# A change to a kernel

A Trainium2 kernel in Tile for eight cores. Each change is traced through the code before it is run; then its result is given, and at the end why.

## The inputs

From the reference program:

~~~python
D_MODEL = 2048
BATCH = 1
SEQ = 512
DEPTH = 1
RW_HEADS = 16
RW_HEAD = 64
RW_DIM = RW_HEADS * RW_HEAD
DECAY_LORA = 96
ICLR_LORA = 96
GATE_LORA = 256
GN_EPS = 64e-5
ATT_HEADS = 16
ATT_KV_HEADS = 4
ATT_GROUP = ATT_HEADS // ATT_KV_HEADS
ATT_HEAD = 64
ATT_Q_DIM = ATT_HEADS * ATT_HEAD
ATT_KV_DIM = ATT_KV_HEADS * ATT_HEAD
WINDOW = 128
BLOCK = 128
D_FF = 5632
CONV_W = 3
RMS_EPS = 1e-6
NEG_BIG = -1e30
RW_SHIFT_COLS = 3 * RW_DIM + DECAY_LORA + ICLR_LORA + GATE_LORA
ATT_COLS = ATT_Q_DIM + 2 * ATT_KV_DIM
GATE_COLS = 2 * D_MODEL
IN_COLS = RW_SHIFT_COLS + ATT_COLS + GATE_COLS
kernel_name = "hybrid_rwkv7_swa_gated_convffn"
_drawn_inputs = setup_float32
def setup_float32(seed: int = 0) -> dict:
    key = jax.random.key(0)
    ks = jax.random.split(key, 26)
    f32 = jnp.float32
    L = DEPTH
    nrm = lambda k, shape, s: jax.random.normal(k, shape, f32) * s
    return {
        "x": nrm(ks[0], (BATCH, SEQ, D_MODEL), 1.0),
        "norm1_g": 1.0 + nrm(ks[1], (L, D_MODEL), 0.02),
        "w_in": nrm(ks[2], (L, D_MODEL, IN_COLS), D_MODEL ** -0.5),
        "rw_mu": jax.random.uniform(ks[3], (L, RW_SHIFT_COLS), f32),
        "rw_w0": jax.random.uniform(ks[4], (L, RW_DIM), f32, -6.0, -1.0),
        "rw_w2": nrm(ks[5], (L, DECAY_LORA, RW_DIM), 0.1 * DECAY_LORA ** -0.5),
        "rw_a0": nrm(ks[6], (L, RW_DIM), 0.5),
        "rw_a2": nrm(ks[7], (L, ICLR_LORA, RW_DIM), ICLR_LORA ** -0.5),
        "rw_g2": nrm(ks[8], (L, GATE_LORA, RW_DIM), GATE_LORA ** -0.5),
        "rw_k_k": 0.85 + nrm(ks[9], (L, RW_DIM), 0.02),
        "rw_k_a": 1.0 + nrm(ks[10], (L, RW_DIM), 0.02),
        "rw_r_k": nrm(ks[11], (L, RW_HEADS, RW_HEAD), 0.1),
        "rw_gn_w": 1.0 + nrm(ks[12], (L, RW_DIM), 0.02),
        "rw_gn_b": nrm(ks[13], (L, RW_DIM), 0.02),
        "q_norm_g": 1.0 + nrm(ks[14], (L, ATT_HEAD), 0.02),
        "k_norm_g": 1.0 + nrm(ks[15], (L, ATT_HEAD), 0.02),
        "attn_sinks": nrm(ks[16], (L, ATT_HEADS), 0.5),
        "w_branch": nrm(ks[17], (L, RW_DIM + ATT_Q_DIM, D_MODEL), RW_DIM ** -0.5),
        "w_out": nrm(ks[18], (L, D_MODEL, D_MODEL), D_MODEL ** -0.5),
        "norm2_g": 1.0 + nrm(ks[19], (L, D_MODEL), 0.02),
        "w_up": nrm(ks[20], (L, D_MODEL, 2 * D_FF), D_MODEL ** -0.5),
        "conv_w": nrm(ks[21], (L, CONV_W, 2 * D_FF), CONV_W ** -0.5),
        "conv_b": nrm(ks[22], (L, 2 * D_FF), 0.02),
        "w_down": nrm(ks[23], (L, D_FF, D_MODEL), D_FF ** -0.5),
    }
def setup_float32(seed=0):
    import zlib
    import numpy as np
    out = dict(_drawn_inputs(seed))
    spreads = {}
    factors = {'norm1_g': 4.031,
     'rw_w2': 64.0,
     'rw_k_k': 200.0,
     'rw_k_a': 8.0,
     'rw_gn_w': 200.0,
     'rw_gn_b': 200.0,
     'q_norm_g': 200.0,
     'k_norm_g': 200.0,
     'attn_sinks': 31.4,
     'norm2_g': 32.272,
     'conv_b': 32.296}
    for name, (base, spread) in spreads.items():
        noise = np.random.default_rng([zlib.crc32(name.encode()), seed]).standard_normal(out[name].shape)
        drawn = base * np.exp(spread * noise) if base else spread * noise
        out[name] = __import__('jax').numpy.asarray(drawn.astype(out[name].dtype))
    for name, factor in factors.items():
        out[name] = (out[name] * factor).astype(out[name].dtype)
    return out
def setup_inputs():
    return {k: jnp.asarray(v).astype(jnp.bfloat16) for k, v in setup_float32(0).items()}
~~~

## The kernel

This version passes the check below. Parts that the changes do not touch are left out, as marked.

~~~python
import math
import numpy as np
import ml_dtypes
import concourse.bass as bass
from concourse import mybir
BF = mybir.dt.bfloat16
F32 = mybir.dt.float32
ALU = mybir.AluOpType
ACT = mybir.ActivationFunctionType
AX = mybir.AxisListType
G8 = [list(range(8))]
CORES = ("core_a", "core_b", "hbm")
NEG = -1e30
T = 512
HT = 256
LN_C = -0.5 * math.exp(-0.5)
def input_shard_spec():
    last2 = (None, CORES)
    last3 = (None, None, CORES)
    mid3 = (None, CORES, None)
    return {
        "w_branch": last3, "w_out": last3, "w_down": last3,
        "rw_w0": last2, "rw_a0": last2, "rw_k_k": last2, "rw_k_a": last2,
        "rw_gn_w": last2, "rw_gn_b": last2, "rw_r_k": mid3,
        "rw_w2": last3, "rw_a2": last3, "rw_g2": last3,
        "attn_sinks": last2, "norm2_g": last2,
    }
def _consts():
    p = np.arange(128)
    same = (p[:, None] // 64) == (p[None, :] // 64)
    eye = np.eye(128)
    strict_t = (same & (p[:, None] < p[None, :])).astype(float)
    incl_t = (same & (p[:, None] <= p[None, :])).astype(float)
    strict = strict_t.T
    blk = same.astype(float)
    cb = np.concatenate(
        [eye, strict_t, incl_t, strict_t, incl_t, strict, blk, blk / 64.0, eye - blk / 64.0, np.ones((128, 128)), blk[:, [0, 64]]],
        axis=1,
    ).astype(ml_dtypes.bfloat16)
    d = (128 + p[:, None] - np.arange(256)[None, :]).astype(np.float32)
    ok = (d >= 0) & (d < 128)
    slopes = np.exp2(-8.0 * np.arange(1, 17, dtype=np.float32) / 16).astype(np.float32)
    al = np.where(ok[None], -slopes[:, None, None] * d[None], np.float32(NEG)).astype(np.float32)
    al = al.reshape(8, 2, 128, 256).transpose(0, 2, 1, 3).reshape(8 * 128, 512).copy()
    return cb, al, eye.astype(np.float32)
def kernel(tc, ins, outs):
    nc = tc.nc
    V, S, P, TE, SY = nc.vector, nc.scalar, nc.gpsimd, nc.tensor, nc.sync
    pid = SY.partition_id()
    kvh = pid // 2
    cb_np, al_np, eye_np = _consts()
    cb_d = nc.inline_tensor(cb_np, name="constbf")
    al_d = nc.inline_tensor(al_np, name="alibi")
    ey_d = nc.inline_tensor(eye_np, name="eyef")
    win = ins["w_in"][0].rearrange("(k p) c -> p k c", p=128)
    wup = ins["w_up"][0].rearrange("(k p) c -> p k c", p=128)
    with (
        tc.sbuf_pool(name="keep", bufs=1) as kp,
        tc.psum_pool(name="mm", bufs=3) as pmm,
        tc.psum_pool(name="rw", bufs=5) as prw,
    ):
        bp_cm = tc.sbuf_pool(name="big", bufs=1)
        bp = bp_cm.__enter__()
        def big(shape, dt, name, kb):
            return bp.tile(list(shape), dt, name=name, tag=name, offset=int(kb * 1024))
        def mmt(shape=(128, 512), dt=F32):
            return pmm.tile(list(shape), dt, tag="mm", name="mmps")
        def rwt(shape=(128, 512), dt=F32):
            return prw.tile(list(shape), dt, tag="rw", name="rwps")
        cb = kp.tile([128, 10 * 128 + 2], BF, name="cb")
        cbs = lambda i, n=1: cb[:, i * 128:(i + n) * 128]
        ident, mask4, masklow, blk, blk64, center, ones, hsel = (
            cbs(0), cbs(1, 4), cbs(5), cbs(6), cbs(7), cbs(8), cbs(9), cb[:, 10 * 128:10 * 128 + 2])
        SY.dma_start(out=cb[:], in_=cb_d[:, :])
        eyef = kp.tile([128, 128], F32, name="eyef")
        va = kp.tile([32, 128], BF, name="va")
        SY.dma_start(out=va[0:16, :], in_=ins["norm1_g"][0].rearrange("(k p) -> k p", p=128))
        xs = big([128, 4, 2048], BF, "xs", 48)
        xr = ins["x"][0].rearrange("(t p) d -> p t d", p=128)
        SY.dma_start(out=xs[:, 0, :], in_=xr[:, 0, :])
        SY.dma_start(out=xs[:, 1, :], in_=xr[:, 1, :])
        w_l = big([128, 16, 56], BF, "w_l", 88)
        SY.dma_start(out=w_l[:], in_=win[:, :, bass.ds(pid * 56 + 3072, 56)])
        w_r = big([128, 16, 128], BF, "w_r", 94)
        w_k = big([128, 16, 128], BF, "w_k", 90)
        w_v = big([128, 16, 128], BF, "w_v", 98)
        w_q = big([128, 16, 128], BF, "w_q", 80)
        w_kv = big([128, 16, 128], BF, "w_kv", 84)
        SY.dma_start(out=eyef[:], in_=ey_d[:, :])
        SY.dma_start(out=va[16:17, :], in_=ins["rw_mu"][:, bass.ds(pid * 128, 128)])
        SY.dma_start(out=va[17:18, :], in_=ins["rw_mu"][:, bass.ds(pid * 128 + 1024, 128)])
        SY.dma_start(out=va[18:19, :], in_=ins["rw_mu"][:, bass.ds(pid * 128 + 2048, 128)])
        for i, n in enumerate(["rw_w0", "rw_a0", "rw_k_k", "rw_k_a", "rw_gn_w", "rw_gn_b"]):
            SY.dma_start(out=va[19 + i:20 + i, :], in_=ins[n][:, :])
        SY.dma_start(out=va[25:26, :], in_=ins["rw_r_k"].rearrange("a h d -> a (h d)"))
        SY.dma_start(out=va[26:28, :], in_=ins["norm2_g"][0].rearrange("(k p) -> k p", p=128))
        for j in range(2):
            SY.dma_start(out=va[28:29, j * 64:j * 64 + 64], in_=ins["q_norm_g"][:, :])
            SY.dma_start(out=va[29:30, j * 64:j * 64 + 64], in_=ins["k_norm_g"][:, :])
        SY.dma_start(out=va[30:31, 0:56], in_=ins["rw_mu"][:, bass.ds(pid * 56 + 3072, 56)])
        SY.dma_start(out=va[30:31, 56:128], in_=ins["norm1_g"][:, 0:72])
        SY.dma_start(out=va[31:32, :], in_=ins["norm1_g"][:, 0:128])
        SY.dma_start(out=w_k[:], in_=win[:, :, bass.ds(pid * 128 + 1024, 128)])
        SY.dma_start(out=xs[:, 2, :], in_=xr[:, 2, :])
        SY.dma_start(out=xs[:, 3, :], in_=xr[:, 3, :])
        SY.dma_start(out=w_r[:], in_=win[:, :, bass.ds(pid * 128, 128)])
        SY.dma_start(out=w_v[:], in_=win[:, :, bass.ds(pid * 128 + 2048, 128)])
        lw2 = kp.tile([56, 2, 128], BF, name="lw2")
        la2 = kp.tile([56, 3, 128], BF, name="la2")
        lg2 = kp.tile([56, 5, 128], BF, name="lg2")
        P.memset(la2[:], 0.0)
        P.memset(lg2[:], 0.0)
        w2, a2, g2 = ins["rw_w2"][0], ins["rw_a2"][0], ins["rw_g2"][0]
        SY.dma_start(out=lw2[:, 0, :], in_=w2[0:56, :])
        SY.dma_start(out=lw2[0:40, 1, :], in_=w2[56:96, :])
        SY.dma_start(out=la2[40:56, 0, :], in_=a2[0:16, :])
        SY.dma_start(out=la2[:, 1, :], in_=a2[16:72, :])
        SY.dma_start(out=la2[0:24, 2, :], in_=a2[72:96, :])
        SY.dma_start(out=lg2[24:56, 0, :], in_=g2[0:32, :])
        SY.dma_start(out=lg2[:, 1:5, :], in_=g2[32:256, :].rearrange("(j p) c -> p j c", p=56))
        SY.dma_start(out=w_q[:], in_=win[:, :, bass.ds(pid * 128 + 3520, 128)])
        SY.dma_start(out=w_kv[:, :, 0:64], in_=win[:, :, bass.ds(kvh * 64 + 4544, 64)])
        SY.dma_start(out=w_kv[:, :, 64:128], in_=win[:, :, bass.ds(kvh * 64 + 4800, 64)])
        alb = kp.tile([128, 2, 256], F32, name="alb")
        SY.dma_start(out=alb[:].rearrange("p a b -> p (a b)"), in_=al_d[bass.ds(pid * 128, 128), :])
        snk = kp.tile([128, 2], BF, name="snk")
        SY.dma_start(out=snk[:], in_=ins["attn_sinks"][0:1, :].broadcast_to([128, 2]))
        w_b = big([128, 16, 256], BF, "w_b", 24)
        w_o = big([128, 16, 256], BF, "w_o", 32)
        SY.dma_start(out=w_b[:], in_=ins["w_branch"][0].rearrange("(k p) c -> p k c", p=128))
        SY.dma_start(out=w_o[:], in_=ins["w_out"][0].rearrange("(k p) c -> p k c", p=128))
        xo = kp.tile([128, 4, 256], BF, name="xo")
        SY.dma_start(out=xo[:], in_=xr[:, :, bass.ds(pid * 256, 256)])
        vb = kp.tile([44, 128], BF, name="vb")
        cw, cbi = ins["conv_w"][0], ins["conv_b"][0]
        for j in range(3):
            for g in range(2):
                SY.dma_start(out=vb[j * 10 + g * 5:j * 10 + g * 5 + 5, :],
                             in_=cw[j, bass.ds(pid * 704 + g * 5632, 640)].rearrange("(m c) -> m c", c=128))
                SY.dma_start(out=vb[40 + j:41 + j, g * 64:g * 64 + 64],
                             in_=cw[j:j + 1, bass.ds(pid * 704 + g * 5632 + 640, 64)])
        for g in range(2):
            SY.dma_start(out=vb[30 + g * 5:35 + g * 5, :],
                         in_=cbi[bass.ds(pid * 704 + g * 5632, 640)].rearrange("(m c) -> m c", c=128))
            SY.dma_start(out=vb[43:44, g * 64:g * 64 + 64],
                         in_=ins["conv_b"][:, bass.ds(pid * 704 + g * 5632 + 640, 64)])
        w_u0 = big([128, 8, 2, 704], BF, "w_u0", 114)
        for q in range(2):
            for g in range(2):
                SY.dma_start(out=w_u0[:, 4 * q:4 * q + 4, g, :],
                             in_=wup[:, 4 * q:4 * q + 4, bass.ds(pid * 704 + g * 5632, 704)])
        vcol = kp.tile([128, 32], F32, name="vcol")
        vps = rwt((128, 32), BF)
        TE.transpose(vps[:], va[:], ident[0:32, 0:32])
        V.tensor_copy(vcol[:], vps[:])
        g1 = lambda k: vcol[:, k:k + 1]
        mu_r, mu_k, mu_v, w0, a0, k_k, k_a, gn_w, gn_b, r_k, = [vcol[:, 16 + i:17 + i] for i in range(10)]
        n2g = lambda a: vcol[:, 26 + a:27 + a]
        kgain = vcol[:, 29:30]
        mu_l = vcol[0:56, 30:31]
        vx = kp.tile([128, 12], F32, name="vx")
        V.tensor_scalar(vx[:, 0:3], vcol[:, 16:19], -1.0, 1.0, op0=ALU.mult, op1=ALU.add)
        V.tensor_scalar(vx[:, 3:4], vcol[:, 30:31], -1.0, 1.0, op0=ALU.mult, op1=ALU.add)
        V.tensor_scalar(vx[:, 4:6], vcol[:, 19:21], 0.5, None, op0=ALU.mult)
        V.tensor_scalar(vx[:, 6:7], k_a, -1.0, 1.0, op0=ALU.mult, op1=ALU.add)
        V.tensor_scalar(vx[:, 7:8], vcol[:, 28:29], 0.125, None, op0=ALU.mult)
        om_r, om_k, om_v = vx[:, 0:1], vx[:, 1:2], vx[:, 2:3]
        om_l = vx[0:56, 3:4]
        w0h, a0h, omka, qgain = vx[:, 4:5], vx[:, 5:6], vx[:, 6:7], vx[:, 7:8]
        rmask = kp.tile([128, HT], F32, name="rmask")
        P.memset(rmask[:], 1.0)
        P.memset(rmask[:].rearrange("p (c t) -> p c t", t=64)[:, :, 0:1], 0.0)
        hT = big([128, 16, T], BF, "hT", 64)
        rstd = kp.tile([128, T], F32, name="rstd")
        ssq = kp.tile([128, 4], F32, name="ssq")
        rs4 = kp.tile([128, 4], F32, name="rs4")
        junk = big([128, 2048], BF, "junk", 106)
        onesf = kp.tile([128, 128], F32, name="onesf")
        V.memset(onesf[:], 1.0)
        mhalf = kp.tile([128, 8], F32, name="mhalf")
        V.memset(mhalf[:], -0.5)
        def rsq_bcast(src, n, scale, add, name):
            s = kp.tile([128, 8], F32, name="rsq", tag="rsq", bufs=2)
            sv = s[:, 0:2 * n]
            V.tensor_scalar(sv, src, scale, add, op0=ALU.mult, op1=ALU.add)
            P.tensor_tensor(sv, sv, mhalf[:, 0:2 * n], op=ALU.pow)
            X = kp.tile([128, 2, 2, 128], F32, name="rsx", tag="rsx", bufs=1)
            w = 128 // min(n, 2)
            for i in range(0, n, 2):
                c = min(n, 2)
                V.tensor_copy(X[:, i // 2].rearrange("p j (d t) -> p j d t", t=w),
                              sv.rearrange("p (j n) -> p j n", n=n)[:, :, i:i + c].unsqueeze(3).to_broadcast([128, 2, c, w]))
            outp = []
            for i in range(0, n, 2):
                ps = rwt((128, 2, 128))
                for j in range(2):
                    TE.transpose(ps[:, j, :], X[:, i // 2, j, :], eyef[:])
                outp.append(ps[:].rearrange("p j t -> p (j t)"))
            return outp
        def xprep(h):
            for k4 in range(4):
                ps = rwt((128, 4, HT), BF)
                for kk in range(4):
                    for j in range(2):
                        TE.transpose(ps[:, kk, j * 128:(j + 1) * 128],
                                     xs[:, 2 * h + j, (4 * k4 + kk) * 128:(4 * k4 + kk + 1) * 128], ident)
                for kk in range(4):
                    k = 4 * k4 + kk
                    dst = hT[:, k, h * HT:(h + 1) * HT]
                    if kk % 2 == 0:
                        V.tensor_scalar(dst, ps[:, kk, :], g1(k), None, op0=ALU.mult)
                    else:
                        S.activation(dst, ps[:, kk, :], ACT.Copy, scale=g1(k))
            for j in range(2):
                t = 2 * h + j
                S.activation(junk[:], xs[:, t, :], ACT.Square, accum_out=ssq[:, t:t + 1])
            (ps,) = rsq_bcast(ssq[:, 2 * h:2 * h + 2], 1, 1.0 / 2048, 1e-6, "x")
            S.copy(rstd[:, h * HT:(h + 1) * HT], ps)
        def zmm(w, h, m=128, off=0):
            ps = mmt((128, HT))
            for k in range(16):
                TE.matmul(ps[0:m, :], w[:, k, off:off + m], hT[:, k, h * HT:(h + 1) * HT], start=k == 0, stop=k == 15)
            return ps
        zb = {}
        for n in "rkvl":
            zb[n] = kp.tile([128, 1 + HT], F32, name=f"zb_{n}")
            V.memset(zb[n][:, 0:1], 0.0)
        hs = lambda h: slice(h * HT, (h + 1) * HT)
        zshift = {n: [kp.tile([128, HT], F32 if n == "k" else BF, name=f"zs_{n}{h}") for h in range(2)] for n in "rkvl"}
        def zrw(n, w, h, mu, om, m=128):
            ps = zmm(w, h, m)
            z = zb[n]
            if h:
                V.tensor_copy(z[0:m, 0:1], z[0:m, HT:HT + 1])
            V.tensor_tensor(z[0:m, 1:1 + HT], ps[0:m, :], rstd[0:m, hs(h)], op=ALU.mult)
            t = kp.tile([128, HT], F32, name="zt", tag="zt", bufs=2)
            S.activation(t[0:m, :], z[0:m, 1:1 + HT], ACT.Copy, scale=om)
            V.scalar_tensor_tensor(zshift[n][h][0:m, :], z[0:m, 0:HT], mu, t[0:m, :], op0=ALU.mult, op1=ALU.add)
            return zshift[n][h]
        def gather(out, src, pat, stream):
            with tc.collective(replica_groups=G8, shared_outs=[out], sems=1, stream=stream) as cc:
                (recv,) = cc.sems
                inc = cc.remote_dma_broadcast_einops(out, src, remote_sem=recv, repeat=pat)
                cc.wait_inc(recv, inc, acquire=[out])
        lall = [big([56, 8, HT], BF, f"lall{h}", 4 * h) for h in range(2)]
        zr, zk, zv = {}, {}, {}
        for h in range(2):
            xprep(h)
            zl = zrw("l", w_l, h, mu_l, om_l, 56)
            gather(lall[h][:], zl[0:56, :], "R p f -> S p R f", "l")
            zk[h] = zrw("k", w_k, h, mu_k, om_k)
            zr[h] = zrw("r", w_r, h, mu_r, om_r)
            zv[h] = zrw("v", w_v, h, mu_v, om_v)
        w_g = big([128, 16, 512], BF, "w_g", 90)
        SY.dma_start(out=w_g[:, :, 0:256], in_=win[:, :, bass.ds(pid * 256 + 5056, 256)])
        SY.dma_start(out=w_g[:, :, 256:512], in_=win[:, :, bass.ds(pid * 256 + 7104, 256)])
        rp_cm = tc.sbuf_pool(name="rwkv", bufs=1)
        rp = rp_cm.__enter__()
        pb = kp.tile([128, 8, 65], F32, name="pb")
        V.memset(pb[:, :, 0:1], 1.0)
        MQ = kp.tile([128, 8, 2, 128], BF, name="MQ")
        P.memset(MQ[:], 0.0)
        Hs = [None] + [kp.tile([128, 128], BF, name=f"H{c}", tag="H", bufs=3) for c in range(1, 9)]
        omine = [kp.tile([128, 2, HT], BF, name=f"omine{h}") for h in range(2)]
        orw = [big([128, 8, HT], BF, f"orw{h}", 4 * h) for h in range(2)]
        oat = [big([128, 8, HT], BF, f"oat{h}", 8 + 4 * h) for h in range(2)]
        def rf(name, dt=F32, shape=(128, HT), bufs=1):
            return rp.tile(list(shape), dt, name=name, tag=name, bufs=bufs)
        def c4(ap):
            return ap.rearrange("p (c t) -> p c t", t=64)
        def rwkv(h):
# ... lines 272 to 274 left out
            sgt = big([56, 5, HT], F32, f"sgt{h}", 48)
            S.activation(sgt[:], la[:, 3:8, :], ACT.Tanh, scale=0.5)
            sg = big([56, 5, HT], BF, f"sg{h}", 44)
            V.tensor_scalar(sg[:], sgt[:], 0.5, 0.5, op0=ALU.mult, op1=ALU.add)
            wa = rwt((128, 2, HT))
            TE.matmul(wa[:, 0, :], lw2[:, 0, :], th[:, 0, :], start=True, stop=False)
            TE.matmul(wa[:, 0, :], lw2[0:40, 1, :], th[0:40, 1, :], start=False, stop=True)
            TE.matmul(wa[:, 1, :], la2[:, 0, :], la[:, 1, :], start=True, stop=False)
            TE.matmul(wa[:, 1, :], la2[:, 1, :], la[:, 2, :], start=False, stop=False)
            TE.matmul(wa[:, 1, :], la2[0:24, 2, :], la[0:24, 3, :], start=False, stop=True)
            tw = rf("kb")
            S.activation(tw[:], wa[:, 0, :], ACT.Tanh, scale=0.5, bias=w0h)
            ta = rf("rn")
            S.activation(ta[:], wa[:, 1, :], ACT.Tanh, scale=0.5, bias=a0h)
            lw = rf("lw")
            V.tensor_scalar(lw[:], tw[:], LN_C, LN_C, op0=ALU.mult, op1=ALU.add)
            a = rf("a")
            V.tensor_scalar(a[:], ta[:], 0.5, 0.5, op0=ALU.mult, op1=ALU.add)
            L = rf("L")
            V.tensor_tensor_scan(L[:], rmask[:], lw[:], 0.0, op0=ALU.mult, op1=ALU.add)
            pbh = pb[:, 4 * h:4 * h + 4, :]
            S.activation(pbh[:, :, 1:65], c4(L[:]), ACT.Exp)
            eN = rf("eN")
            S.activation(eN[:], L[:], ACT.Exp, scale=-1.0)
            Pc, Pp, Pt = pbh[:, :, 64:65], pbh[:, :, 0:64], pbh[:, :, 1:65]
            k, r, v = zk[h], zr[h], zv[h]
            sq = rf("sq", BF)
            S.activation(sq[:], k[:], ACT.Square, scale=k_k)
            ss = rwt((128, 2, 2))
            for j in range(2):
                TE.matmul(ss[:, j, :], sq[:, j * 128:(j + 1) * 128], hsel, start=True, stop=True)
            sm4 = rf("sm4", F32, (128, 4))
            V.tensor_scalar(sm4[:], ss[:].rearrange("p j d -> p (j d)"), 1e-24, None, op0=ALU.max)
            (rn,) = rsq_bcast(sm4[:], 2, 1.0, 0.0, "k")
            kkn = rf("kkn")
            V.scalar_tensor_tensor(kkn[:], k[:], k_k, rn, op0=ALU.mult, op1=ALU.mult)
            AR = big([128, 2, HT], BF, f"AR{h}", 46.5)
            V.scalar_tensor_tensor(c4(AR[:, 0, :]), c4(kkn[:]), -1.0, Pp, op0=ALU.mult, op1=ALU.mult)
# ... lines 313 to 315 left out
            BK = big([128, 2, HT], F32, f"BK{h}", 108)
# ... lines 317 to 346 left out
            TM = big([128, 2, 4, 128], BF, f"TM{h}", 106)
            V.tensor_copy(TM[:], tmp[:])
            AT = big([128, 4, 4, 128], BF, f"AT{h}", 53)
            N = [rf("N", BF, (128, 4, 128), bufs=2)] + [None] * 5
# ... lines 351 to 400 left out
            WZ = rf("WZ", BF, (128, 4, 2, 64))
# ... lines 402 to 464 left out
        vtm = rp.tile([128, 4, 64], BF, name="vtm")
        snkf = rp.tile([128, 2], F32, name="snkf")
        V.tensor_copy(snkf[:], snk[:])
        def att(h):
            ps = zmm(w_q, h)
            qz = big([128, HT], F32, f"qz{h}", 59)
# ... lines 471 to 498 left out
            for u in range(4):
# ... lines 500 to 502 left out
                rows = slice(hd * 64, hd * 64 + 64)
                ps = rwt((128, 256))
                TE.matmul(ps[:, lo:256], qn[rows, j * 128:(j + 1) * 128], kn[rows, n * 128 - 128 + lo:(n + 1) * 128], start=True, stop=True)
                V.tensor_tensor(sc[:, u, lo:], ps[:, lo:], alb[:, hd, lo:], op=ALU.add)
                V.reduce_max(mx[:, u:u + 1], sc[:, u, lo:], axis=AX.X)
            mxa = rf("mxa", F32, (128, 2, 2))
            V.tensor_tensor(mxa[:], mx[:].rearrange("p (j d) -> p j d", d=2), snkf[:].unsqueeze(1).to_broadcast([128, 2, 2]), op=ALU.max)
            nm = rf("nm", F32, (128, 4))
            V.tensor_scalar(nm[:], mxa[:].rearrange("p j d -> p (j d)"), -1.0, None, op0=ALU.mult)
            es = rf("es", F32, (128, 2, 2))
            V.tensor_tensor(es[:], snkf[:].unsqueeze(1).to_broadcast([128, 2, 2]), mxa[:], op=ALU.subtract)
            S.activation(es[:], es[:], ACT.Exp)
            for u in range(4):
                n = 2 * h + u // 2
                lo = 0 if n else 128
                S.activation(pr[:, u, lo:], sc[:, u, lo:], ACT.Exp, bias=nm[:, u:u + 1], accum_out=den[:, u:u + 1])
            V.tensor_tensor(den[:], den[:], es[:].rearrange("p j d -> p (j d)"), op=ALU.add)
            V.reciprocal(den[:], den[:])
            for u in range(4):
                n = 2 * h + u // 2
                lo = 0 if n else 128
                V.tensor_scalar(pr[:, u, lo:], pr[:, u, lo:], den[:, u:u + 1], None, op0=ALU.mult)
                for b in range(2):
                    if n or b:
                        TE.transpose(pT_ps[:, u, b, :], pr[:, u, b * 128:(b + 1) * 128], ident)
            if h:
                S.copy(pT[:], pT_ps[:])
            else:
                S.copy(pT[:, 0:2, 1, :], pT_ps[:, 0:2, 1, :])
                S.copy(pT[:, 2:4], pT_ps[:, 2:4])
            op = rwt((128, 2, 128))
            for u in range(4):
                j, hd = u // 2, u % 2
# ... lines 536 to 542 left out
        for h in range(2):
            att(h)
        gts = [big([128, 4, HT], BF, f"gts{h}", 40 + 2 * h) for h in range(2)]
        for h in range(2):
            for m in range(4):
                ps = zmm(w_g, h, 128, m * 128)
                gz = kp.tile([128, HT], F32, name="gz", tag="zt", bufs=2)
                V.tensor_tensor(gz[:], ps[:], rstd[:, hs(h)], op=ALU.mult)
                S.activation(gz[:], gz[:], ACT.Tanh, scale=0.5)
                P.tensor_scalar(gts[h][:, m, :], gz[:], 0.5, 0.5, op0=ALU.mult, op1=ALU.add)
        rp_cm.__exit__(None, None, None)
        w_u1 = big([128, 8, 2, 704], BF, "w_u1", 64)
        for q in range(2):
            for g in range(2):
                SY.dma_start(out=w_u1[:, 4 * q:4 * q + 4, g, :],
                             in_=wup[:, 8 + 4 * q:12 + 4 * q, bass.ds(pid * 704 + g * 5632, 704)])
        w_uk = lambda k: (w_u0 if k < 8 else w_u1)[:, k % 8]
        w_mix = big([128, 16, 2, 64], BF, "w_mix", 86)
        P.tensor_copy(w_mix[:, 0:8], w_u0[:, :, :, 640:704])
        P.tensor_copy(w_mix[:, 8:16], w_u1[:, :, :, 640:704])
        w_d = big([128, 8, 6, 256], BF, "w_d", 90)
        wdr = ins["w_down"][0].rearrange("(r q) c -> q r c", r=8)
        for i in range(5):
            SY.dma_start(out=w_d[:, :, i, :], in_=wdr[i * 128:(i + 1) * 128])
        SY.dma_start(out=w_d[0:64, :, 5, :], in_=wdr[640:704])
        fp_cm = tc.sbuf_pool(name="ffn", bufs=1, reuse_waits="tile")
        fp = fp_cm.__enter__()
        ymine = [kp.tile([128, 2, HT], BF, name=f"ymine{h}") for h in range(2)]
        yall = []
        hmine = [kp.tile([128, 2, HT], BF, name=f"hmine{h}") for h in range(2)]
        hall = []
        x1T = [kp.tile([128, 2, HT], BF, name=f"x1T{h}") for h in range(2)]
        rstd2 = [kp.tile([128, HT], F32, name=f"rstd2_{h}") for h in range(2)]
        def branch(h):
            for m in range(2):
                acc = []
                for b, src in ((1, oat[h]), (0, orw[h])):
                    ps = mmt((128, HT))
                    for k in range(8):
                        TE.matmul(ps[:], w_b[:, b * 8 + k, m * 128:(m + 1) * 128], src[:, k, :], start=k == 0, stop=k == 7)
                    t = kp.tile([128, HT], F32, name="bt", tag="bt", bufs=2)
                    V.tensor_tensor(t[:], gts[h][:, 2 * b + m, :], ps[:], op=ALU.mult)
                    acc.append(t)
                V.tensor_tensor(ymine[h][:, m, :], acc[0][:], acc[1][:], op=ALU.add)
            yall.append(big([128, 8, 2, HT], BF, f"yall{h}", 16))
            gather(yall[h][:], ymine[h][:], "R p a f -> S p R a f", f"o{h}")
        def outp(h):
            sqx = kp.tile([128, 2, HT], BF, name="sqx", tag="sqx", bufs=1)
            for m in range(2):
                ps = mmt((128, HT))
                for k in range(16):
                    TE.matmul(ps[:], w_o[:, k, m * 128:(m + 1) * 128], yall[h][:, k // 2, k % 2, :], start=k == 0, stop=k == 15)
                    if k == 0:
                        for j in range(2):
                            TE.matmul(ps[:, j * 128:(j + 1) * 128], xo[:, 2 * h + j, m * 128:(m + 1) * 128], ident,
                                      start=False, stop=False)
                V.tensor_scalar(hmine[h][:, m, :], ps[:], n2g(m), None, op0=ALU.mult)
                S.activation(sqx[:, m, :], ps[:], ACT.Square)
                S.copy(x1T[h][:, m, :], ps[:])
            hall.append(big([128, 8, 2, HT], BF, f"hall{h}", 48 + 8 * h))
            gather(hall[h][:], hmine[h][:], "R p a f -> S p R a f", f"o{h}")
            sp = rwt((128, 2))
            for j in range(2):
                for m in range(2):
                    TE.matmul(sp[:, j:j + 1], sqx[:, m, j * 128:(j + 1) * 128], ones[:, 0:1], start=m == 0, stop=m == 1)
            sm = kp.tile([128, 2], F32, name="sm", tag="sm", bufs=2)
            V.tensor_copy(sm[:], sp[:])
            sall = kp.tile([128, 8, 2], F32, name="sall", tag="sall", bufs=2)
            gather(sall[:], sm[:], "R p f -> S p R f", f"s{h}")
            ssum = kp.tile([128, 2], F32, name="ssum", tag="ssum", bufs=2)
# ... lines 613 to 618 left out
        vcb = fp.tile([128, 44], F32, name="vcb")
        vps2 = rwt((128, 44), BF)
        TE.transpose(vps2[:], vb[:], ident[0:44, 0:44])
        V.tensor_copy(vcb[:], vps2[:])
        def cvec(j, m):
            if m == 10:
                c = 40 + j
            else:
                c = j * 10 + m
            return vcb[:, c:c + 1]
        halo = fp.tile([128, 11, 2], BF, name="halo")
        fmine = [fp.tile([128, 6, HT], BF, name=f"fmine{h}") for h in range(2)]
        fall = [big([128, 8, 5, HT], BF, f"fall{h}", 24 * h) for h in range(2)]
        frem = [big([64, 8, HT], BF, f"frem{h}", 24 * h + 20) for h in range(2)]
        def conv(m, h):
            ps = mmt((128, HT))
            for k in range(16):
                kr, ka = k // 2, k % 2
                rhs = hall[h][:, kr, ka, :]
                if m < 10:
                    TE.matmul(ps[:], w_uk(k)[:, m // 5, (m % 5) * 128:(m % 5 + 1) * 128], rhs, start=k == 0, stop=k == 15)
                else:
                    TE.matmul(ps[:], w_mix[:, k, :, :].rearrange("p g c -> p (g c)"), rhs, start=k == 0, stop=k == 15)
            u = fp.tile([128, 2 + HT], BF, name="u", tag="u", bufs=6)
            if h:
                V.tensor_copy(u[:, 0:2], halo[:, m, :])
            else:
                V.memset(u[:, 0:2], 0.0)
            V.tensor_tensor(u[:, 2:], ps[:], rstd2[h][:], op=ALU.mult)
            if h == 0:
                V.tensor_copy(halo[:, m, :], u[:, HT:])
            c = fp.tile([128, HT], BF, name="cv", tag="cv", bufs=4)
            c2 = fp.tile([128, HT], F32, name="cv2", tag="cv2", bufs=4)
            S.activation(c2[:], u[:, 2:], ACT.Identity, scale=cvec(2, m), bias=cvec(3, m))
            V.scalar_tensor_tensor(c2[:], u[:, 1:1 + HT], cvec(1, m), c2[:], op0=ALU.mult, op1=ALU.add)
            V.scalar_tensor_tensor(c[:], u[:, 0:HT], cvec(0, m), c2[:], op0=ALU.mult, op1=ALU.add)
            return c
        def up(h):
            for i in range(6):
                if i < 5:
                    cv = conv(i, h)
                    cg = conv(5 + i, h)
                    s = fp.tile([128, HT], BF, name="sl", tag="sl", bufs=2)
                    S.activation(s[:], cg[:], ACT.Silu)
                    V.tensor_tensor(fmine[h][:, i, :], s[:], cv[:], op=ALU.mult)
                else:
                    c = conv(10, h)
                    s = fp.tile([128, HT], BF, name="sl", tag="sl", bufs=2)
                    S.activation(s[0:64, :], c[64:128, :], ACT.Silu)
                    V.tensor_tensor(fmine[h][0:64, 5, :], s[0:64, :], c[0:64, :], op=ALU.mult)
# ... lines 669 to 678 left out
        def down(h):
            for j in range(2):
                t = 2 * h + j
                ts = slice(j * 128, (j + 1) * 128)
                ps = rwt((128, 256))
                for a in range(2):
                    TE.matmul(ps[:, a * 128:(a + 1) * 128], x1T[h][:, a, ts], ident, start=a == 0, stop=False, skip_group_check=True)
                for i in range(5):
                    for r in range(8):
# ... lines 688 to 690 left out
                om = fp.tile([128, 256], BF, name="om", tag="om", bufs=4)
# ... lines 692 to 695 left out
        for h in range(2):
            down(h)
        fp_cm.__exit__(None, None, None)
        bp_cm.__exit__(None, None, None)
~~~

## The check

Each version is built for the chip and then run in the instruction-level simulator with its race detector on. The run must end, and the outputs must be finite and agree with the reference within bounds. A version can fail by a data race, a semaphore race, a deadlock, NaN or inf, wrong values, a read of memory that it has not written, or a refusal by the build. The simulator fills memory that was never written with NaN and refuses most reads of bytes that still belong to an earlier tile. Tile gives a tile its slot at its first write; tiles of one tag take their slots in the order in which the code first writes them, while other ready work may be reordered; a deadlock over slots is found when the kernel is built.

## Change 1, to the kernel above

~~~diff
--- before.py
+++ after.py
@@ -58,6 +58,7 @@
         tc.sbuf_pool(name="keep", bufs=1) as kp,
         tc.psum_pool(name="mm", bufs=3) as pmm,
         tc.psum_pool(name="rw", bufs=5) as prw,
+        tc.manual_schedule(engines={mybir.EngineType.SP}),
     ):
         bp_cm = tc.sbuf_pool(name="big", bufs=1)
         bp = bp_cm.__enter__()
@@ -69,104 +70,95 @@
             return prw.tile(list(shape), dt, tag="rw", name="rwps")
         cb = kp.tile([128, 10 * 128 + 2], BF, name="cb")
         cbs = lambda i, n=1: cb[:, i * 128:(i + n) * 128]
-        ident, mask4, masklow, blk, blk64, center, ones, hsel = (
-            cbs(0), cbs(1, 4), cbs(5), cbs(6), cbs(7), cbs(8), cbs(9), cb[:, 10 * 128:10 * 128 + 2])
-        SY.dma_start(out=cb[:], in_=cb_d[:, :])
+        ident_t = kp.tile([128, 128], BF, name="ident")
+        ident = ident_t[:]
+        mask4, masklow, blk, blk64, center, ones, hsel = (
+            cbs(1, 4), cbs(5), cbs(6), cbs(7), cbs(8), cbs(9), cb[:, 10 * 128:10 * 128 + 2])
         eyef = kp.tile([128, 128], F32, name="eyef")
-        va = kp.tile([32, 128], BF, name="va")
-        SY.dma_start(out=va[0:16, :], in_=ins["norm1_g"][0].rearrange("(k p) -> k p", p=128))
+        vg = kp.tile([16, 128], BF, name="vg")
+        va = kp.tile([16, 128], BF, name="va")
         xs = big([128, 4, 2048], BF, "xs", 48)
         xr = ins["x"][0].rearrange("(t p) d -> p t d", p=128)
-        SY.dma_start(out=xs[:, 0, :], in_=xr[:, 0, :])
-        SY.dma_start(out=xs[:, 1, :], in_=xr[:, 1, :])
         w_l = big([128, 16, 56], BF, "w_l", 88)
-        SY.dma_start(out=w_l[:], in_=win[:, :, bass.ds(pid * 56 + 3072, 56)])
         w_r = big([128, 16, 128], BF, "w_r", 94)
         w_k = big([128, 16, 128], BF, "w_k", 90)
         w_v = big([128, 16, 128], BF, "w_v", 98)
         w_q = big([128, 16, 128], BF, "w_q", 80)
         w_kv = big([128, 16, 128], BF, "w_kv", 84)
-        SY.dma_start(out=eyef[:], in_=ey_d[:, :])
-        SY.dma_start(out=va[16:17, :], in_=ins["rw_mu"][:, bass.ds(pid * 128, 128)])
-        SY.dma_start(out=va[17:18, :], in_=ins["rw_mu"][:, bass.ds(pid * 128 + 1024, 128)])
-        SY.dma_start(out=va[18:19, :], in_=ins["rw_mu"][:, bass.ds(pid * 128 + 2048, 128)])
-        for i, n in enumerate(["rw_w0", "rw_a0", "rw_k_k", "rw_k_a", "rw_gn_w", "rw_gn_b"]):
-            SY.dma_start(out=va[19 + i:20 + i, :], in_=ins[n][:, :])
-        SY.dma_start(out=va[25:26, :], in_=ins["rw_r_k"].rearrange("a h d -> a (h d)"))
-        SY.dma_start(out=va[26:28, :], in_=ins["norm2_g"][0].rearrange("(k p) -> k p", p=128))
-        for j in range(2):
-            SY.dma_start(out=va[28:29, j * 64:j * 64 + 64], in_=ins["q_norm_g"][:, :])
-            SY.dma_start(out=va[29:30, j * 64:j * 64 + 64], in_=ins["k_norm_g"][:, :])
-        SY.dma_start(out=va[30:31, 0:56], in_=ins["rw_mu"][:, bass.ds(pid * 56 + 3072, 56)])
-        SY.dma_start(out=va[30:31, 56:128], in_=ins["norm1_g"][:, 0:72])
-        SY.dma_start(out=va[31:32, :], in_=ins["norm1_g"][:, 0:128])
-        SY.dma_start(out=w_k[:], in_=win[:, :, bass.ds(pid * 128 + 1024, 128)])
-        SY.dma_start(out=xs[:, 2, :], in_=xr[:, 2, :])
-        SY.dma_start(out=xs[:, 3, :], in_=xr[:, 3, :])
-        SY.dma_start(out=w_r[:], in_=win[:, :, bass.ds(pid * 128, 128)])
-        SY.dma_start(out=w_v[:], in_=win[:, :, bass.ds(pid * 128 + 2048, 128)])
         lw2 = kp.tile([56, 2, 128], BF, name="lw2")
         la2 = kp.tile([56, 3, 128], BF, name="la2")
         lg2 = kp.tile([56, 5, 128], BF, name="lg2")
-        P.memset(la2[:], 0.0)
-        P.memset(lg2[:], 0.0)
+        V.memset(la2[:], 0.0)
+        V.memset(lg2[:], 0.0)
         w2, a2, g2 = ins["rw_w2"][0], ins["rw_a2"][0], ins["rw_g2"][0]
+        alb = kp.tile([128, 2, 256], F32, name="alb")
+        snk = kp.tile([128, 2], BF, name="snk")
+        xo = kp.tile([128, 4, 256], BF, name="xo")
+        vb = kp.tile([44, 128], BF, name="vb")
+        w_b = big([128, 16, 256], BF, "w_b", 24)
+        w_o = big([128, 16, 256], BF, "w_o", 32)
+        w_u0 = big([128, 8, 2, 704], BF, "w_u0", 114)
+        SY.dma_start(out=ident, in_=cb_d[:, 0:128])
+        SY.dma_start(out=vg[:], in_=ins["norm1_g"][0].rearrange("(k p) -> k p", p=128))
+        SY.dma_start(out=xs[:, 0, :], in_=xr[:, 0, :])
+        SY.dma_start(out=xs[:, 1, :], in_=xr[:, 1, :])
+        SY.dma_start(out=w_l[:], in_=win[:, :, bass.ds(pid * 56 + 3072, 56)])
+        SY.dma_start(out=eyef[:], in_=ey_d[:, :])
+        SY.dma_start(out=va[0:3, :],
+                     in_=ins["rw_mu"][0, 0:3072].rearrange("(j c) -> j c", c=1024)[:, bass.ds(pid * 128, 128)])
+        SY.dma_start(out=va[14:15, 0:56], in_=ins["rw_mu"][:, bass.ds(pid * 56 + 3072, 56)])
+        SY.dma_start(out=w_k[:], in_=win[:, :, bass.ds(pid * 128 + 1024, 128)])
+        for i, n in enumerate(["rw_w0", "rw_a0", "rw_k_k", "rw_k_a"]):
+            SY.dma_start(out=va[3 + i:4 + i, :], in_=ins[n][:, :])
+        SY.dma_start(out=w_r[:], in_=win[:, :, bass.ds(pid * 128, 128)])
+        for i, n in enumerate(["rw_gn_w", "rw_gn_b"]):
+            SY.dma_start(out=va[7 + i:8 + i, :], in_=ins[n][:, :])
+        SY.dma_start(out=va[9:10, :], in_=ins["rw_r_k"].rearrange("a h d -> a (h d)"))
+        SY.dma_start(out=va[10:12, :], in_=ins["norm2_g"][0].rearrange("(k p) -> k p", p=128))
+        SY.dma_start(out=w_v[:], in_=win[:, :, bass.ds(pid * 128 + 2048, 128)])
+        for j in range(2):
+            SY.dma_start(out=va[12:13, j * 64:j * 64 + 64], in_=ins["q_norm_g"][:, :])
+            SY.dma_start(out=va[13:14, j * 64:j * 64 + 64], in_=ins["k_norm_g"][:, :])
+        SY.dma_start(out=xs[:, 2, :], in_=xr[:, 2, :])
+        SY.dma_start(out=xs[:, 3, :], in_=xr[:, 3, :])
+        SY.dma_start(out=cb[:, 128:], in_=cb_d[:, 128:])
         SY.dma_start(out=lw2[:, 0, :], in_=w2[0:56, :])
         SY.dma_start(out=lw2[0:40, 1, :], in_=w2[56:96, :])
         SY.dma_start(out=la2[40:56, 0, :], in_=a2[0:16, :])
         SY.dma_start(out=la2[:, 1, :], in_=a2[16:72, :])
         SY.dma_start(out=la2[0:24, 2, :], in_=a2[72:96, :])
+        SY.dma_start(out=w_q[:], in_=win[:, :, bass.ds(pid * 128 + 3520, 128)])
         SY.dma_start(out=lg2[24:56, 0, :], in_=g2[0:32, :])
         SY.dma_start(out=lg2[:, 1:5, :], in_=g2[32:256, :].rearrange("(j p) c -> p j c", p=56))
-        SY.dma_start(out=w_q[:], in_=win[:, :, bass.ds(pid * 128 + 3520, 128)])
         SY.dma_start(out=w_kv[:, :, 0:64], in_=win[:, :, bass.ds(kvh * 64 + 4544, 64)])
         SY.dma_start(out=w_kv[:, :, 64:128], in_=win[:, :, bass.ds(kvh * 64 + 4800, 64)])
-        alb = kp.tile([128, 2, 256], F32, name="alb")
         SY.dma_start(out=alb[:].rearrange("p a b -> p (a b)"), in_=al_d[bass.ds(pid * 128, 128), :])
-        snk = kp.tile([128, 2], BF, name="snk")
         SY.dma_start(out=snk[:], in_=ins["attn_sinks"][0:1, :].broadcast_to([128, 2]))
-        w_b = big([128, 16, 256], BF, "w_b", 24)
-        w_o = big([128, 16, 256], BF, "w_o", 32)
-        SY.dma_start(out=w_b[:], in_=ins["w_branch"][0].rearrange("(k p) c -> p k c", p=128))
-        SY.dma_start(out=w_o[:], in_=ins["w_out"][0].rearrange("(k p) c -> p k c", p=128))
-        xo = kp.tile([128, 4, 256], BF, name="xo")
         SY.dma_start(out=xo[:], in_=xr[:, :, bass.ds(pid * 256, 256)])
-        vb = kp.tile([44, 128], BF, name="vb")
         cw, cbi = ins["conv_w"][0], ins["conv_b"][0]
-        for j in range(3):
+        def late_loads():
+            SY.dma_start(out=w_b[:], in_=ins["w_branch"][0].rearrange("(k p) c -> p k c", p=128))
+            SY.dma_start(out=w_o[:], in_=ins["w_out"][0].rearrange("(k p) c -> p k c", p=128))
+            for q in range(2):
+                for g in range(2):
+                    SY.dma_start(out=w_u0[:, 4 * q:4 * q + 4, g, :],
+                                 in_=wup[:, 4 * q:4 * q + 4, bass.ds(pid * 704 + g * 5632, 704)])
+            for j in range(3):
+                for g in range(2):
+                    SY.dma_start(out=vb[j * 10 + g * 5:j * 10 + g * 5 + 5, :],
+                                 in_=cw[j, bass.ds(pid * 704 + g * 5632, 640)].rearrange("(m c) -> m c", c=128))
+                    SY.dma_start(out=vb[40 + j:41 + j, g * 64:g * 64 + 64],
+                                 in_=cw[j:j + 1, bass.ds(pid * 704 + g * 5632 + 640, 64)])
             for g in range(2):
-                SY.dma_start(out=vb[j * 10 + g * 5:j * 10 + g * 5 + 5, :],
-                             in_=cw[j, bass.ds(pid * 704 + g * 5632, 640)].rearrange("(m c) -> m c", c=128))
-                SY.dma_start(out=vb[40 + j:41 + j, g * 64:g * 64 + 64],
-                             in_=cw[j:j + 1, bass.ds(pid * 704 + g * 5632 + 640, 64)])
-        for g in range(2):
-            SY.dma_start(out=vb[30 + g * 5:35 + g * 5, :],
-                         in_=cbi[bass.ds(pid * 704 + g * 5632, 640)].rearrange("(m c) -> m c", c=128))
-            SY.dma_start(out=vb[43:44, g * 64:g * 64 + 64],
-                         in_=ins["conv_b"][:, bass.ds(pid * 704 + g * 5632 + 640, 64)])
-        w_u0 = big([128, 8, 2, 704], BF, "w_u0", 114)
-        for q in range(2):
-            for g in range(2):
-                SY.dma_start(out=w_u0[:, 4 * q:4 * q + 4, g, :],
-                             in_=wup[:, 4 * q:4 * q + 4, bass.ds(pid * 704 + g * 5632, 704)])
+                SY.dma_start(out=vb[30 + g * 5:35 + g * 5, :],
+                             in_=cbi[bass.ds(pid * 704 + g * 5632, 640)].rearrange("(m c) -> m c", c=128))
+                SY.dma_start(out=vb[43:44, g * 64:g * 64 + 64],
+                             in_=ins["conv_b"][:, bass.ds(pid * 704 + g * 5632 + 640, 64)])
         vcol = kp.tile([128, 32], F32, name="vcol")
-        vps = rwt((128, 32), BF)
-        TE.transpose(vps[:], va[:], ident[0:32, 0:32])
-        V.tensor_copy(vcol[:], vps[:])
+        vgp = rwt((128, 16), BF)
+        TE.transpose(vgp[:], vg[:], ident[0:16, 0:16])
+        V.tensor_copy(vcol[:, 0:16], vgp[:])
         g1 = lambda k: vcol[:, k:k + 1]
-        mu_r, mu_k, mu_v, w0, a0, k_k, k_a, gn_w, gn_b, r_k, = [vcol[:, 16 + i:17 + i] for i in range(10)]
-        n2g = lambda a: vcol[:, 26 + a:27 + a]
-        kgain = vcol[:, 29:30]
-        mu_l = vcol[0:56, 30:31]
-        vx = kp.tile([128, 12], F32, name="vx")
-        V.tensor_scalar(vx[:, 0:3], vcol[:, 16:19], -1.0, 1.0, op0=ALU.mult, op1=ALU.add)
-        V.tensor_scalar(vx[:, 3:4], vcol[:, 30:31], -1.0, 1.0, op0=ALU.mult, op1=ALU.add)
-        V.tensor_scalar(vx[:, 4:6], vcol[:, 19:21], 0.5, None, op0=ALU.mult)
-        V.tensor_scalar(vx[:, 6:7], k_a, -1.0, 1.0, op0=ALU.mult, op1=ALU.add)
-        V.tensor_scalar(vx[:, 7:8], vcol[:, 28:29], 0.125, None, op0=ALU.mult)
-        om_r, om_k, om_v = vx[:, 0:1], vx[:, 1:2], vx[:, 2:3]
-        om_l = vx[0:56, 3:4]
-        w0h, a0h, omka, qgain = vx[:, 4:5], vx[:, 5:6], vx[:, 6:7], vx[:, 7:8]
         rmask = kp.tile([128, HT], F32, name="rmask")
         P.memset(rmask[:], 1.0)
         P.memset(rmask[:].rearrange("p (c t) -> p c t", t=64)[:, :, 0:1], 0.0)
@@ -179,6 +171,8 @@
         V.memset(onesf[:], 1.0)
         mhalf = kp.tile([128, 8], F32, name="mhalf")
         V.memset(mhalf[:], -0.5)
+        half = kp.tile([128, 1], F32, name="half")
+        V.memset(half[:], 0.5)
         def rsq_bcast(src, n, scale, add, name):
             s = kp.tile([128, 8], F32, name="rsq", tag="rsq", bufs=2)
             sv = s[:, 0:2 * n]
@@ -216,6 +210,23 @@
                 S.activation(junk[:], xs[:, t, :], ACT.Square, accum_out=ssq[:, t:t + 1])
             (ps,) = rsq_bcast(ssq[:, 2 * h:2 * h + 2], 1, 1.0 / 2048, 1e-6, "x")
             S.copy(rstd[:, h * HT:(h + 1) * HT], ps)
+        xprep(0)
+        mu_r, mu_k, mu_v, w0, a0, k_k, k_a, gn_w, gn_b, r_k, = [vcol[:, 16 + i:17 + i] for i in range(10)]
+        n2g = lambda a: vcol[:, 26 + a:27 + a]
+        kgain = vcol[:, 29:30]
+        mu_l = vcol[0:56, 30:31]
+        vps = rwt((128, 15), BF)
+        TE.transpose(vps[:], va[0:15, :], ident[0:15, 0:15])
+        V.tensor_copy(vcol[:, 16:31], vps[:])
+        vx = kp.tile([128, 12], F32, name="vx")
+        V.tensor_scalar(vx[:, 0:3], vcol[:, 16:19], -1.0, 1.0, op0=ALU.mult, op1=ALU.add)
+        V.tensor_scalar(vx[:, 3:4], vcol[:, 30:31], -1.0, 1.0, op0=ALU.mult, op1=ALU.add)
+        V.tensor_scalar(vx[:, 4:6], vcol[:, 19:21], 0.5, None, op0=ALU.mult)
+        V.tensor_scalar(vx[:, 6:7], k_a, -1.0, 1.0, op0=ALU.mult, op1=ALU.add)
+        V.tensor_scalar(vx[:, 7:8], vcol[:, 28:29], 0.125, None, op0=ALU.mult)
+        om_r, om_k, om_v = vx[:, 0:1], vx[:, 1:2], vx[:, 2:3]
+        om_l = vx[0:56, 3:4]
+        w0h, a0h, omka, qgain = vx[:, 4:5], vx[:, 5:6], vx[:, 6:7], vx[:, 7:8]
         def zmm(w, h, m=128, off=0):
             ps = mmt((128, HT))
             for k in range(16):
@@ -245,7 +256,8 @@
         lall = [big([56, 8, HT], BF, f"lall{h}", 4 * h) for h in range(2)]
         zr, zk, zv = {}, {}, {}
         for h in range(2):
-            xprep(h)
+            if h:
+                xprep(h)
             zl = zrw("l", w_l, h, mu_l, om_l, 56)
             gather(lall[h][:], zl[0:56, :], "R p f -> S p R f", "l")
             zk[h] = zrw("k", w_k, h, mu_k, om_k)
@@ -254,6 +266,7 @@
         w_g = big([128, 16, 512], BF, "w_g", 90)
         SY.dma_start(out=w_g[:, :, 0:256], in_=win[:, :, bass.ds(pid * 256 + 5056, 256)])
         SY.dma_start(out=w_g[:, :, 256:512], in_=win[:, :, bass.ds(pid * 256 + 7104, 256)])
+        late_loads()
         rp_cm = tc.sbuf_pool(name="rwkv", bufs=1)
         rp = rp_cm.__enter__()
         pb = kp.tile([128, 8, 65], F32, name="pb")
@@ -549,7 +562,7 @@
                 gz = kp.tile([128, HT], F32, name="gz", tag="zt", bufs=2)
                 V.tensor_tensor(gz[:], ps[:], rstd[:, hs(h)], op=ALU.mult)
                 S.activation(gz[:], gz[:], ACT.Tanh, scale=0.5)
-                P.tensor_scalar(gts[h][:, m, :], gz[:], 0.5, 0.5, op0=ALU.mult, op1=ALU.add)
+                S.activation(gts[h][:, m, :], gz[:], ACT.Identity, scale=0.5, bias=half[:, 0:1])
         rp_cm.__exit__(None, None, None)
         w_u1 = big([128, 8, 2, 704], BF, "w_u1", 64)
         for q in range(2):
@@ -558,8 +571,6 @@
                              in_=wup[:, 8 + 4 * q:12 + 4 * q, bass.ds(pid * 704 + g * 5632, 704)])
         w_uk = lambda k: (w_u0 if k < 8 else w_u1)[:, k % 8]
         w_mix = big([128, 16, 2, 64], BF, "w_mix", 86)
-        P.tensor_copy(w_mix[:, 0:8], w_u0[:, :, :, 640:704])
-        P.tensor_copy(w_mix[:, 8:16], w_u1[:, :, :, 640:704])
         w_d = big([128, 8, 6, 256], BF, "w_d", 90)
         wdr = ins["w_down"][0].rearrange("(r q) c -> q r c", r=8)
         for i in range(5):
@@ -662,6 +673,9 @@
                     S.activation(s[:], cg[:], ACT.Silu)
                     V.tensor_tensor(fmine[h][:, i, :], s[:], cv[:], op=ALU.mult)
                 else:
+                    if h == 0:
+                        V.tensor_copy(w_mix[:, 0:8], w_u0[:, :, :, 640:704])
+                        V.tensor_copy(w_mix[:, 8:16], w_u1[:, :, :, 640:704])
                     c = conv(10, h)
                     s = fp.tile([128, HT], BF, name="sl", tag="sl", bufs=2)
                     S.activation(s[0:64, :], c[64:128, :], ACT.Silu)
~~~

### Trace

1. The hunks in order.
 - A manual schedule is entered for SP only.
 - `ident` becomes its own tile `ident_t`. `cb` columns 128 onward arrive by a later DMA.
 - `va` shrinks from [32,128] to [16,128], and norm1 moves to `vg` [16,128].
 - The memsets of `la2` and `lg2` go from P to V.
 - The initial loads are reordered, and those of `w_b`, `w_o`, `w_u0` and `vb` go into `late_loads()`.
 - The one transpose of 32 rows becomes two: `vgp` (16 rows) and `vps` (15 rows), both in tag "rw".
 - `half` is added.
 - `xprep(0)` moves ahead of the vector setup, and the loop skips it for h=0.
 - `late_loads()` follows the `w_g` loads.
 - The gate's last operation goes from P to S with bias `half`.
 - The `w_mix` copies go from P, before `up`, to V, inside `up(0)`.

2. Are all bytes behind `ident` and `cb` written under the names that read them? `SY.dma_start(out=ident, in_=cb_d[:, 0:128])` fills the whole `ident_t`. `cb[:, 128:]` is 1282-128=1154 columns, from the same columns of `cb_d`. Every remaining view, `cbs(1, 4)` to `cbs(9)` and the `hsel` slice at 1280, starts at column 128 or later. Column block 0 of `cb` has no printed reader left. These reads are covered.

3. Does `vg` cover what its transpose reads? The load of `norm1_g` is 2048 values as 16 rows by 128 columns, so it fills `vg[:]`. The transpose against `ident[0:16, 0:16]` gives [128,16], copied to `vcol[:, 0:16]`. `xprep(0)` reads `g1(k)` for k from 0 to 15 only, plus `xs` rows 0 and 1, `eyef` and `mhalf`, all written or queued above it. The early call is served.

4. Do the new row numbers of `va` match the columns that the names read? The copy goes to `vcol[:, 16:31]`, so column = row + 16.
 - Rows 0 to 2 give mu_r, mu_k and mu_v at 16 to 18. The source is `rw_mu[0, 0:3072]` as [3,1024], sliced at pid*128, so row j starts at j*1024 + pid*128, which equals the old offsets.
 - Rows 3 to 6 give w0, a0, k_k, k_a at 19 to 22; rows 7 and 8 give gn_w, gn_b at 23 and 24.
 - Row 9 gives r_k at 25, rows 10 and 11 norm2 at 26 and 27, rows 12 and 13 the q and k gains at 28 and 29, row 14 mu_l at 30.
 The mapping is right throughout.

5. Is each of those 15 rows full over 128 columns? The transpose reads `va[0:15, :]`, that is every column.
 - Rows 0 to 2: 128 columns from the slice.
 - Rows 3 to 9: one 128-wide row each, as the sharded vectors have 1024/8 = 128 values.
 - Rows 10 and 11: 256 values as two rows.
 - Rows 12 and 13: j=0 writes columns 0:64, j=1 writes 64:128.
 - Row 14: `SY.dma_start(out=va[14:15, 0:56], ...)` writes 56 columns, and no other line names row 14.

6. Does something else fill `va[14, 56:128]`? The removed code had `SY.dma_start(out=va[30:31, 56:128], in_=ins["norm1_g"][:, 0:72])` for exactly that tail. It is deleted with no counterpart, and there is no memset of `va`. Thus 72 bf16 values on partition 14 have no writer, and `TE.transpose(vps[:], va[0:15, :], ident[0:15, 0:15])` takes them as input on all eight cores, whatever the schedule.

7. Where do those values go? By the Trainium skill's tensor-engine page, a PE transpose has the data as one operand and identity as the other. At the least, output partitions 56 to 127 of column 14 carry the fill, which the copy to `vcol[:, 16:31]` reads. `V.tensor_scalar(vx[:, 3:4], vcol[:, 30:31], ...)` later reads all 128 partitions of `vcol` column 30. The uses `mu_l` and `om_l` stop at partition 56, so that column alone would not reach an output. If the transpose were summed as a product, NaN times zero would also spoil columns 16 to 29 on partitions 56 to 127. The unwritten read exists either way.

8. Is the odd count of 15 a second problem? The Trainium skill's PSUM page says that a 2-byte transpose writes slots in pairs and pads a last unpaired one with zero. The sixteenth half-word lies at bytes 30 to 31 of the tile's own bank, and only `vps[:]` with 15 columns is read. It does no harm. `vcol[:, 31]` stays unwritten, but no printed line reads it.

9. Can SP in program order block itself? The order is first loads, then `w_g` at 90 to 106 KiB, which waits for the h=1 `zmm` reads of `w_k` (90), `w_r` (94) and `w_v` (98). All inputs of those reads are issued earlier on SP. Then `late_loads()` brings `w_b` (24 to 32), `w_o` (32 to 40) and `w_u0` (114 to 136), needed first by branch, `outp` and conv work later in the code. `vb` is read only by the `vps2` transpose afterwards. No printed consumer precedes its producer. How collective instructions interact with the manual schedule is not printed.

10. Is the moved `w_mix` sound? It is 16*2*64*2 = 4096 bytes at 86 to 90 KiB; `w_u1` ends at 86 and `w_d` starts at 90. The h=0 copies precede `conv(10, 0)`, the first reader, and h=1 reuses the data. Both operands are in SBUF, legal on VectorE.

11. Is the gate change sound? `S.activation(..., ACT.Identity, scale=0.5, bias=half[:, 0:1])` computes 0.5*gz + 0.5. The bias is a [128,1] fp32 tile set by `V.memset(half[:], 0.5)`. The value equals the earlier formula.

12. Do the moved memsets stay ordered with their DMAs? `V.memset(la2[:], 0.0)` and the one for `lg2` stand before the partial loads, and Tile tracks the write-after-write. This closes.

13. Weighing: the one certain fault is the read of `va[14:15, 56:128]` by the `vps` transpose, early in the run and independent of the schedule. Its symptom in the simulator is NaN fill, so a report as NaN on the way is the near alternative; the cause is memory that nothing wrote. The forecast is a failure by a read of never-written memory.

Verdict before the run: it reads memory that it has not written, or goes out of bounds (chance of passing: 10 in 100).

### Result

The version produced NaN or inf.

~~~text
concourse.bass_interp.WorkerFailure: Worker process crashed during simulation: 1 (exit code 1), 2 (exit code 1), 3 (exit code 1), 4 (exit code 1), 5 (exit code 1), 6 (exit code 1), 7 (exit code 1), 8 (exit code 1)
Worker 1 raised bass_rust.NonfiniteError: rwps_254 has 72 nan elements, 3.75%
(The other workers' errors are in this exception's `raised`, and on stderr.)
~~~

## Trying a fix

Steps 5 to 7 found it: `vps` is [128, 15], 1920 elements, and the 72 NaN of `rwps_254`, 3.75%, are the unwritten `va[14:15, 56:128]` after the transpose. The repair tried here is to write those 72 columns, as the deleted filler load from `norm1_g` did.

~~~diff
--- before.py
+++ after.py
@@ -108,4 +108,5 @@
                      in_=ins["rw_mu"][0, 0:3072].rearrange("(j c) -> j c", c=1024)[:, bass.ds(pid * 128, 128)])
         SY.dma_start(out=va[14:15, 0:56], in_=ins["rw_mu"][:, bass.ds(pid * 56 + 3072, 56)])
+        SY.dma_start(out=va[14:15, 56:128], in_=ins["norm1_g"][:, 0:72])
         SY.dma_start(out=w_k[:], in_=win[:, :, bass.ds(pid * 128 + 1024, 128)])
         for i, n in enumerate(["rw_w0", "rw_a0", "rw_k_k", "rw_k_a"]):
~~~

With 56 + 72 = 128 columns written, all 15 rows are full before the `vps` transpose, so its output is finite; `mu_l` and `om_l` still read only partitions 0 to 55. The load adds no tile or space. The remaining risk is a fault hidden behind this early stop: the manual SP order around the collectives, the late loads at fixed offsets, or the moved `w_mix` copies. Traced through the printed lines, each holds. Chance of passing: 87 in 100.

The patched version passed the check.

The run confirms that loading the tail of row 14 ends the failure, and that the rest of the change, taken together, passes; no hunk was tested alone, and the patched version was not run on a chip. The try said too much where it wrote that the manual SP order around the collectives holds when traced through the printed lines: step 9 had left that point open, and parts of the kernel are left out, so only this run speaks for it. The patch cures the read of unwritten bytes and keeps the change. It gives up only the saving of one small load on SP. Row 15 of `va` stays unwritten, but the transpose stops at row 14, so no other place needs mending.

## Why change 1 failed

The check's text says that memory never written holds NaN. The message shows that a NaN in an intermediate tile, here the PSUM tile `rwps_254`, can already end the run, before any output is compared. A transpose reads its whole input, whatever slices are taken afterwards. Before the change the filler loads from `norm1_g` kept every row of `va` full.

On a chip those 72 places would hold stale bytes. If the transpose only moves them, they end in partitions 56 to 127 of columns that `mu_l` and `om_l` do not read; whether a stale NaN or infinity could also reach other columns there is not shown.

The trace in hindsight. The cause was reached: steps 5 and 6 decided it, and they hold. Step 13 forecast "a failure by a read of never-written memory" and named NaN only as "the near alternative"; the reported failure is the NaN that this read produced.

Step 7's open case, a summed product spoiling columns 16 to 29, is settled for the simulator: with column 30 that would give 72 × 15 = 1080 NaN, not 72. Step 9 left the collectives under the manual schedule open; the patched version keeps that schedule, with one load added, and passes. No second fault showed.

To carry over. When rows of a staging tile are repacked and filler loads are dropped, count the columns written in each row against the whole extent that the transpose reads, even if later slices ignore the surplus.
